# A change to a kernel

A Trainium2 kernel in Tile for eight cores. Each change is traced through the code before it is run; then its result is given, and at the end why.

## The inputs

From the reference program:

~~~python
D_MODEL = 2048
BATCH = 1
SEQ = 512
DEPTH = 1
MEM_LEN = 256
HEAD_DIM = 64
A_WIDTH = 3 * D_MODEL // 8
A_HEADS = A_WIDTH // HEAD_DIM
A_PATTERNS = ((128, 1), (512, 4), (2048, 16))
B_WIDTH = D_MODEL // 4
B_HEADS = B_WIDTH // HEAD_DIM
BLOCK_Q = 128
C_HEADS = 4
C_VW = 3 * D_MODEL // 8
C_DV = C_VW // C_HEADS
C_DK = C_DV // 2
C_KW = C_HEADS * C_DK
C_GATE_RANK = 16
C_GATE_TAU = 16.0
C_CHUNK = 64
MIX_WIDTH = A_WIDTH + B_WIDTH + C_VW
PROJ_SPLITS = (A_WIDTH, A_WIDTH, A_WIDTH, B_WIDTH, B_WIDTH, B_WIDTH, B_HEADS, C_KW, C_KW, C_VW, C_VW, C_GATE_RANK)
PROJ_WIDTH = sum(PROJ_SPLITS)
CROSS_HEADS = 4
CROSS_DH = 128
CROSS_WIDTH = CROSS_HEADS * CROSS_DH
D_FF = ((8 * D_MODEL // 3 + 127) // 128) * 128
CONV_W = 3
REL_BUCKETS = 32
REL_MAX_DIST = 2048
EPS = 1e-6
kernel_name = 'hybrid_dilated_fox_gla_block'
_drawn_inputs = setup_float32
def setup_float32(seed: int = 0) -> dict:
    key = jax.random.key(0)
    ks = jax.random.split(key, 21)
    def nrm(k, shape, scale):
        return jax.random.normal(k, shape, jnp.float32) * scale
    def gain(k, shape):
        return 1.0 + 0.05 * jax.random.normal(k, shape, jnp.float32)
    return {
        'x': nrm(ks[0], (BATCH, SEQ, D_MODEL), 1.0),
        'mem': nrm(ks[1], (BATCH, MEM_LEN, D_MODEL), 1.0),
        'rel_table': nrm(ks[2], (REL_BUCKETS, A_HEADS), 0.5),
        'mem_norm': gain(ks[3], (D_MODEL,)),
        'norm_final': gain(ks[4], (D_MODEL,)),
        'norm_mix': gain(ks[5], (DEPTH, D_MODEL)),
        'w_in': nrm(ks[6], (DEPTH, D_MODEL, PROJ_WIDTH), D_MODEL ** -0.5),
        'f_bias': 3.0 + nrm(ks[7], (DEPTH, B_HEADS), 0.1),
        'c_gate_w2': nrm(ks[8], (DEPTH, C_GATE_RANK, C_KW), C_GATE_RANK ** -0.5),
        'c_gate_b': nrm(ks[9], (DEPTH, C_KW), 0.1),
        'c_norm': gain(ks[10], (DEPTH, C_DV)),
        'w_out': nrm(ks[11], (DEPTH, MIX_WIDTH, D_MODEL), MIX_WIDTH ** -0.5),
        'norm_cross': gain(ks[12], (DEPTH, D_MODEL)),
        'w_cq': nrm(ks[13], (DEPTH, D_MODEL, CROSS_WIDTH), D_MODEL ** -0.5),
        'w_ckv': nrm(ks[14], (DEPTH, D_MODEL, 2 * CROSS_WIDTH), D_MODEL ** -0.5),
        'w_co': nrm(ks[15], (DEPTH, CROSS_WIDTH, D_MODEL), CROSS_WIDTH ** -0.5),
        'norm_ffn': gain(ks[16], (DEPTH, D_MODEL)),
        'w_up': nrm(ks[17], (DEPTH, D_MODEL, 2 * D_FF), D_MODEL ** -0.5),
        'conv_w': nrm(ks[18], (DEPTH, CONV_W, D_FF), CONV_W ** -0.5),
        'conv_b': nrm(ks[19], (DEPTH, D_FF), 0.02),
        'w_down': nrm(ks[20], (DEPTH, D_FF, D_MODEL), D_FF ** -0.5),
    }
def setup_float32(seed=0):
    import zlib
    import numpy as np
    out = dict(_drawn_inputs(seed))
    spreads = {}
    factors = {'mem_norm': 7.73,
     'f_bias': 54.48,
     'c_gate_b': 3.45,
     'c_norm': 2.95,
     'norm_cross': 8.0,
     'conv_b': 36.901,
     'norm_ffn': 8.0}
    for name, (base, spread) in spreads.items():
        noise = np.random.default_rng([zlib.crc32(name.encode()), seed]).standard_normal(out[name].shape)
        drawn = base * np.exp(spread * noise) if base else spread * noise
        out[name] = __import__('jax').numpy.asarray(drawn.astype(out[name].dtype))
    for name, factor in factors.items():
        out[name] = (out[name] * factor).astype(out[name].dtype)
    return out
def setup_inputs():
    return {k: jnp.asarray(v).astype(jnp.bfloat16) for k, v in setup_float32(0).items()}
~~~

## The kernel

This version passes the check below. Parts that the changes do not touch are left out, as marked.

~~~python
import math
import numpy as np
import ml_dtypes
import concourse.bass as bass
from concourse import mybir
G = 2
S, D, KT = 512, 2048, 16
R = S // G
NB = R // 128
NCH = R // 64
RO = R // 8
EPS = 1e-6
# ... lines 13 to 16 left out
BF = mybir.dt.bfloat16
HF = mybir.dt.float16
F32 = mybir.dt.float32
# ... lines 20 to 30 left out
def _bucket(dist):
    d = np.maximum(dist, 1).astype(np.float32)
    large = 16 + (np.log(d / 16) / math.log(2048 / 16) * 16).astype(np.int32)
    return np.where(dist < 16, dist, np.minimum(large, 31)).astype(np.int32)
def _bias_tables():
    t = np.zeros((3, 34, 640), np.float32)
    t[:, 32] = NEG
    for n, top in enumerate((511, 383, 511)):
        for u in range(639):
            d = top - u
            if 0 <= d < S:
                c = int(d <= 128) + int(d % 4 == 0) + int(d % 16 == 0)
                if c:
                    t[n, _bucket(np.array([d]))[0], u] = 1.0
                    hi = np.float32(ml_dtypes.bfloat16(math.log(c)))
# ... lines 46 to 48 left out
class Plan:
    HOP = 0.12
    def __init__(self):
        self.free = {}
        self.flags = {}
        self.slots = {}
        self.ready = 0.0
        self.last = None
        self.queue = []
        self.dma = 0.0
        self.bias = 0.0
    def issue(self, engine, cost, latency=0.0):
        start = max(self.free.get(engine, 0.0), self.ready + (self.HOP if self.last != engine else 0.0))
# ... lines 62 to 69 stand in the diff
            self.dma = max(self.dma, at) + cost
            if f:
                self.flags[f] = self.dma + 2.0
            if f and f == flag:
                break
    def eta(self, flag):
        if flag in self.flags:
            return self.flags[flag]
        t = self.dma
        for at, cost, f in self.queue:
            t = max(t, at) + cost
            if f == flag:
                return t + 2.0
        return None
    def send(self, cost):
        t = self.ready + 0.8
        self.drain(t + 1.0)
        self.dma = max(self.dma, t) + cost
        return self.dma + 1.5
    def add(self, flag, at=None):
        self.flags[flag] = self.ready if at is None else at
    def spawn(self, gen):
        self.threads.append([self.ready, self.last, gen, None, 0.0])
    def run(self, *gens):
        self.threads = threads = [[0.0, None, *(g if isinstance(g, tuple) else (0.0, g))] for g in gens]
        threads[:] = [[t, e, g, None, bias] for t, e, bias, g in threads]
        while threads:
            best = key = None
            for t in threads:
                blocked, at = t[3], t[0]
                if blocked is not None:
# ... lines 101 to 103 left out
                    else:
# ... lines 105 to 107 left out
                        at = max(at, *etas)
                now = self.free.get("PE", 0.0)
                k = ((max(at, now) if t[4] > 0 else at + t[4]), t[4]) if at <= now else (at, t[4])
                if best is None or k < key:
                    best, key = t, k
            assert best is not None, [t[3] for t in threads]
            if isinstance(best[3], tuple):
                for f in best[3]:
                    if f not in self.flags:
                        self.drain(0.0, f)
                best[0] = max([best[0]] + [self.flags[f] for f in best[3]])
            self.ready, self.last, best[3] = best[0], best[1], None
# ... lines 120 to 124 left out
            best[0], best[1] = self.ready, self.last
            if isinstance(r, float):
                best[0] = max(best[0], r)
            elif r is not None:
                best[3] = r
class Engine:
    def __init__(self, real, name, plan):
        self._real, self._name, self._plan = real, name, plan
    def __getattr__(self, op):
# ... lines 134 to 136 left out
        def call(*a, **k):
# ... lines 138 to 143 left out
            if self._name == "PE":
                cost = max(n * 0.52e-3 * (4 if op == "matmul" and k["rhs"].dtype == F32 else 1), 0.03)
            elif self._name == "ACT":
                cost, latency = 0.1 + n * 0.84e-3, 0.12
            elif self._name == "POOL":
                cost = 0.1 + n * 1.1e-3
            else:
                src = k.get("in_", k.get("in0", a[1] if len(a) > 1 else None))
                fast = op in ("tensor_copy", "tensor_scalar") and src.space != bass.MemoryType.PSUM
                cost = 0.07 + n * (0.55e-3 if fast else 1.04e-3)
            self._plan.issue(self._name, cost, latency)
# ... lines 155 to 159 left out
def _kernel(tc, ins, outs):
    nc = tc.nc
    F = Plan()
    pool, sync = nc.gpsimd, nc.sync
    pe, dve, act = Engine(nc.tensor, "PE", F), Engine(nc.vector, "DVE", F), Engine(nc.scalar, "ACT", F)
    gp = Engine(nc.gpsimd, "POOL", F)
# ... lines 166 to 171 stand in the diff
    causal_c = nc.inline_tensor(causal.astype(bf16), name="causal_c")
    triu_c = nc.inline_tensor(np.triu(np.ones((64, 64), np.float32)), name="triu_c")
    sel_np = np.zeros((4, 64, 8), np.float32)
    for m in range(4):
        sel_np[m, :, 2 * m:2 * m + 2] = 1.0
    sel_c = nc.inline_tensor(sel_np, name="sel_c")
# ... lines 178 to 181 left out
    const_guard, cp = enter("const", "left")
    wq_guard, wqp = enter("wq", "left")
    pb_guard, pb = enter("attn", "left")
    pa_guard, p1 = enter("proj", "right")
    psum_guard = tc.psum_pool(name="ps", bufs=1)
    pp = psum_guard.__enter__()
    COUNT = {"big": 3, "att": 3, "gla": 2}
    F.slots = {t: [0.0] * n for t, n in COUNT.items()}
    F.slots.update({t: [0.0] for t in ("cross",)})
    def plain(tag, shape, dt, name):
        return pp.tile(shape, dt, tag=tag, bufs=COUNT[tag], name=name)
    def slot(tag, shape, dt, name):
# ... lines 194 to 197 left out
        if t > F.ready:
            F.ready = t
# ... lines 200 to 209 left out
    def glp(shape, dt=F32, name="gla"):
        return slot("gla", shape, dt, name)
    def give(tag):
        F.slots[tag].append(F.ready)
    def wait(*flags):
        if not all(f in F.flags for f in flags):
            yield flags
        F.ready = max([F.ready] + [F.flags[f] for f in flags])
    def until(t):
        if t > F.ready:
            yield float(t)
# ... lines 221 to 225 left out
    def enter_exchange(stream, outs, sems):
        aps = [t[:] for t in outs]
        with tc.collective(replica_groups=GROUPS, shared_outs=aps, sems=sems, stream=stream) as cc:
            cc.wait_entry_barrier(synchronizes=aps)
        return [cc, list(cc.sems)]
    ALL, EACH = dict(repeat="R p f -> S p R f"), dict(rearrange="R p S f -> S p R f")
    def send(block, cost, *parts):
        cc, slots = block
# ... lines 234 to 238 left out
        return F.send(cost)
    def gather(block, dst, src):
        return send(block, size(dst[:]) * 2 / 0.36e6, (dst, src[:], ALL))
# ... lines 242 to 245 left out
    def copy(e, out, in_, scale=None):
        if e is act:
            act.activation(out, in_, ACTF.Copy, scale=1.0 if scale is None else scale)
        elif scale is None:
            dve.tensor_copy(out, in_)
        else:
            dve.tensor_scalar(out=out, in0=in_, scalar1=scale, scalar2=None, op0=ALU.mult)
    wT = [p1.tile([128, KT, 128], BF, name=f"wT{i}") for i in range(3)]
    wT.append(p1.tile([128, KT, 112], BF, name="wT3"))
    wT.append(p1.tile([128, KT, 97], BF, name="wT4"))
    wRc = p1.tile([128, KT, 192], BF, name="wRc")
    O_QA, O_KA, O_VA, O_QB, O_KB, O_VB, O_F = 0, 768, 1536, 2304, 2816, 3328, 3840
    O_CQ, O_CK, O_CV, O_CR, O_GL = 3848, 4232, 4616, 5384, 6152
    ident = cp.tile([128, 128], HF, name="ident")
    identb = p1.tile([128, 128], BF, name="identb")
    grows = cp.tile([32, 128], BF, name="grows")
    gcols = cp.tile([128, 4, KT], BF, name="gcols")
    gains = {n: gcols[:, i, :] for i, n in enumerate(("norm_mix", "mem_norm", "norm_cross", "norm_ffn"))}
    side_t = wqp.tile([128, 2, D], BF, tag="w_co0", bufs=1, name="side")
# ... lines 265 to 267 left out
    pid = sync.partition_id()
    apid = act.partition_id()
    pair = pid // 2
    for b in range(4):
        e, i = ((sync, pid), (act, apid))[b % 2]
        e.dma_start(out=xo[16 * b:16 * b + 16, :], in_=ins["x"][0, bass.ds(i * 16 + b * 128, 16), :])
    sync.dma_start(out=side[64:96, :], in_=ins["mem"][0, bass.ds(pid * 32, 32), :])
    act.dma_start(out=identb[:], in_=identb_c[:, :])
    act.dma_start(out=gains["norm_mix"], in_=ins["norm_mix"][0].rearrange("(p k) -> p k", k=KT))
    act.preload_act_table_set(TABLE)
    act.dma_start(out=gains["mem_norm"], in_=ins["mem_norm"].rearrange("(p k) -> p k", k=KT))
    for i, n in enumerate(("norm_cross", "norm_ffn")):
# ... lines 280 to 293 stand in the diff
    col(wT[3], 96, 16, slice(O_GL, O_GL + 16), "w3")
    col(wT[4], 0, 96, bass.ds(pair * 96 + O_CK, 96))
    qA = pb.tile([64, S], HF, name="qA")
    kA = pb.tile([128, S], HF, name="kA")
    qH = pb.tile([128, G, R // 2], HF, name="qH")
# ... lines 299 to 301 left out
    Cc = [pb.tile([97, R + 1], F32, name=f"Cc{g}") for g in range(G)]
    states = pb.tile([96, G * NCH + 1, 96], F32, name="states")
    eAB = [pb.tile([128, 8, R], HF, name=f"eAB{g}") for g in range(G)]
    eC = [pb.tile([96, 8, R], HF, name=f"eC{g}") for g in range(G)]
# ... lines 306 to 312 stand in the diff
    a2a = [cp.tile([128, 8, 2 * RO], HF, name=f"a2a{g}") for g in range(G)]
    a_outs = [t[:] for t in (*xg, xm, kvT, *ssaC, *eC, *eAB, *eH, *a2a)]
    a_block = tc.collective(replica_groups=GROUPS, shared_outs=a_outs, sems=32, stream="a")
    acc = a_block.__enter__()
    xa = [acc, list(acc.sems)]
# ... lines 318 to 320 left out
    rel = cp.tile([34, 2], BF, name="rel")
    dve.memset(rel[:], 1.0)
    oh = [pb.tile([34, 640], BF, tag=t, bufs=1, name="oh") for t in ("sg", "osb")]
    fb_b = cp.tile([128, 1], BF, name="fb_b")
    cw2 = cp.tile([16, 96], BF, name="cw2")
    cgb_b = cp.tile([96, 1], BF, name="cgb_b")
    cn_bc = cp.tile([64, 96], BF, name="cn_bc")
    cmask = pb.tile([128, 512], BF, name="cmask")
    triu = cp.tile([64, 64], F32, name="triu")
    sel = cp.tile([64, 8], F32, name="sel")
    with nc.allow_non_contiguous_dma(reason="small vectors"):
        pool.dma_start(out=rel[0:32, 0:1], in_=ins["rel_table"][:, bass.ds(ppid, 1)])
        pool.dma_start(out=rel[0:32, 1:2], in_=ins["rel_table"][:, bass.ds(ppair + 8, 1)])
        pool.dma_start(out=oh[0][:], in_=onehot_c[0, :, :])
        pool.dma_start(out=oh[1][:], in_=onehot_c[bass.ds(phalf + 1, 1), :, :].rearrange("a p r -> (a p) r"))
        pool.dma_start(out=ident[:], in_=ident_c[:, :])
        pool.dma_start(out=cw2[:], in_=ins["c_gate_w2"][0, :, bass.ds(ppair * 96, 96)])
        pool.dma_start(out=cgb_b[:], in_=ins["c_gate_b"][0, bass.ds(ppair * 96, 96)].unsqueeze(1))
        pool.dma_start(out=fb_b[:], in_=ins["f_bias"][0:1, bass.ds(ppid, 1)].to_broadcast([128, 1]))
        pool.dma_start(out=triu[:], in_=triu_c[:, :])
        pool.dma_start(out=cmask[:], in_=causal_c[:, :])
        pool.dma_start(out=cn_bc[:], in_=ins["c_norm"][0:1, bass.ds(phalf * 96, 96)].to_broadcast([64, 96]))
        pool.dma_start(out=sel[:], in_=sel_c[bass.ds(ppair, 1), :, :].rearrange("a p r -> (a p) r"))
    acc.wait_entry_barrier(synchronizes=a_outs)
    a_block.__exit__(None, None, None)
    onesb = cp.tile([128, 128], BF, name="onesb")
    dve.memset(onesb[:], 1.0)
    eps_t = cp.tile([128, 1], F32, name="eps_t")
    dve.memset(eps_t[:], EPS)
    onesf = cp.tile([128, 128], F32, name="onesf")
    dve.memset(onesf[:], 1.0)
    fb = cp.tile([128, 1], F32, name="fb")
    cgb = cp.tile([96, 1], F32, name="cgb")
    toe = [pb.tile([128, 512], F32, name=f"toe{h}") for h in range(2)]
    pidv = dve.partition_id()
    halfv = pidv % 2
    halfa = apid % 2
    w_cq = wqp.tile([128, KT, 512], BF, name="w_cq")
# ... lines 359 to 366 stand in the diff
        col(wRc, 96, 96, bass.ds(pid * 96 + O_CR, 96), "wc", after)
        col(wT[2], 0, 64, bass.ds(pid * 64 + O_QB, 64))
        col(wT[2], 64, 64, bass.ds(pid * 64 + O_KB, 64), "w2")
        for t, o in ((0, O_QA), (1, O_KA)):
            col(wT[t], 0, 64, bass.ds(pid * 64 + o, 64))
            col(wT[t], 64, 64, bass.ds(pair * 64 + (o + 512), 64), f"w{t}")
        yield from wait("toe_out")
        wRa = W["a"] = p1.tile([128, KT, 192], BF, tag="wRa", bufs=1, name="wRa")
        col(wRa, 0, 64, bass.ds(pid * 64 + O_VA, 64))
        col(wRa, 64, 64, bass.ds(pair * 64 + (O_VA + 512), 64))
        col(wRa, 128, 64, bass.ds(pid * 64 + O_VB, 64), "wa")
        bulk_load(wck, ins["w_ckv"][0].rearrange("(p k) c -> p k c", k=KT), 1.56, "wck")
        wout = ins["w_out"][0]
        bulk_load(woH[:], wout[512:768, :].rearrange("(r p) c -> p r c", p=64), 0.4)
        t = pb.tile([128, 2, 8, 256], BF, name="wo")
        bulk_load(t[0:64, 0], wout[0:512, :].rearrange("(r p) c -> p r c", p=64), 0.8)
        bulk_load(t[64:128, 0], wout[768:1280, :].rearrange("(r p) c -> p r c", p=64), 0.8)
        bulk_load(t[0:96, 1], wout[1280:2048, :].rearrange("(r p) c -> p r c", p=96), 1.2, "wo")
        wo["AB"], wo["C"] = t[:, 0], t[0:96, 1]
        yield from wait("sss0")
        for k in range(0, KT, 4):
            if k == CQ:
# ... lines 389 to 394 stand in the diff
            sync.dma_start(out=cws[20 + i:21 + i, 64:112], in_=src[bass.ds(pid * FC + 640, 48)].unsqueeze(0))
    def inv_sqrt(out, ss, n):
        act.activation(out, ss, ACTF.Ln, bias=eps_t[0:out.shape[0], :], scale=1.0 / n)
# ... lines 398 to 400 left out
    xv = [t[:].rearrange("p r (k b f) -> p k b r f", b=NB, f=16) for t in xg]
    def blocks(g):
        yield from wait(f"x{g}")
        for k in range(0, KT, 4):
            for b in range(NB):
                o = xc[g][:, k:k + 4, b, :].rearrange("p k (r f) -> p k r f", f=16)
# ... lines 407 to 412 stand in the diff
        junk2 = pb.tile([96, D // 2], BF, tag="sbuf_s", bufs=3, name="junk2")
        ss = pb.tile([96, 4], F32, name="ss")
        act.activation(junk[:], side[:, 0:D // 2], ACTF.Square, accum_out=ss[:, 0:1])
        dve.tensor_tensor_reduce(out=junk2[:], in0=side[:, D // 2:D], in1=side[:, D // 2:D], scale=1.0, scalar=0.0,
                                 op0=ALU.mult, op1=ALU.add, accum_out=ss[:, 1:2])
# ... lines 418 to 420 left out
        dve.tensor_scalar(out=dg[:, 0, :], in0=identb[0:96, 0:96], scalar1=ss[:, 3:4], scalar2=None, op0=ALU.mult)
        dve.scalar_tensor_tensor(out=dg[:, 1, :], in0=identb[0:96, 0:96], scalar=ss[:, 3:4], in1=dg[:, 0, :],
                                 op0=ALU.mult, op1=ALU.subtract)
        ps = []
        for hk in range(2):
# ... lines 426 to 429 left out
            ps.append(p)
        def out(n, halves, gain):
            t = pb.tile([128, KT, 32], HF, tag="pT", bufs=3, name="xn0")
            w = KT // len(halves)
            dst = (*xg, xm)[n]
            for i, p in enumerate(halves):
                k = slice(i * w, i * w + w)
                dve.tensor_tensor(out=t[:, k, :], in0=p, in1=gains[gain][:, k].unsqueeze(2).to_broadcast([128, w, 32]), op=ALU.mult)
                part = slice(i * w * 32, (i + 1) * w * 32)
                F.add(f"x{n}" if i + 1 == len(halves) else f"x{n}a",
                      send(xa, 2.9 / len(halves), (dst[:, :, part], t[:, k, :].rearrange("p k f -> p (k f)"), ALL)))
# ... lines 441 to 446 stand in the diff
        yield from own_rows()
        gt = yield from glp([128, 32], BF, name="gp")
        pe.transpose(gt[:], grows[:], identb[:32, :32])
        dve.tensor_copy(gcols[:, 2:4, :].rearrange("p g k -> p (g k)"), gt[:])
        give("gla")
# ... lines 452 to 455 left out
                pe.matmul(p[:, k, :], lhsT=sidek[:, k, :], rhs=dg[:, h, 64:96], start=(h == 0), stop=(h == 1))
        yield
# ... lines 458 to 464 stand in the diff
            for c0 in (0, 320):
                ps = yield from glp([1, 320], name="vecp")
                pe.matmul(ps[:], lhsT=rel[:, h:h + 1], rhs=oh[h][:, c0:c0 + 320], start=True, stop=True)
                dve.tensor_copy(vec[:, c0:c0 + 320], ps[:])
                give("gla")
            v = vec
            src = bass.AP(tensor=v.tensor, offset=v.offset + 127, ap=[list(v.ap[0]), [-1, 128], [1, 512]])
            pool.dma_start(out=toe[h][:], in_=src)
            yield
        F.add("toe", F.ready + 6.0)
        F.add("toe_out", 0.0)
# ... lines 476 to 487 left out
    def rproj(b, w, n):
        yield from wait(f"xc{b // NB}")
        yield from wait(f"w{w}")
        ps = yield from big([128, n], name="rp")
        for k in range(KT):
            pe.matmul(ps[:], lhsT=xc[b // NB][:, k, b % NB, :], rhs=W[w][:, k, :], start=(k == 0), stop=(k == KT - 1))
# ... lines 494 to 496 left out
    def proj_cq(g):
        st = sts[g]
        ps = yield from tproj(g, 3, 112)
        def evacuate():
# ... lines 501 to 507 left out
            F.add(f"gate{g}")
# ... lines 509 to 563 left out
    def gates(g):
        st = sts[g]
        yield from wait(f"gate{g}", f"ck{g}", *([f"f{g - 1}"] if g else []))
        gate = yield from glp([96, R], name="gate")
        pe.matmul(gate[:], lhsT=cw2[:], rhs=st["glT"][:], start=True, stop=True)
        yield
        gm = st["gm"]
        ga = pb.tile([97, R], F32, tag="ga", bufs=1, name="ga")
        dve.tensor_scalar(out=gm[0:96, :], in0=gate[:], scalar1=cgb[:], scalar2=None, op0=ALU.add)
        give("gla")
        yield
        act.activation(ga[:], gm[:], ACTF.Abs)
        act.activation(ga[:], ga[:], ACTF.Exp, scale=-1.0)
        act.activation(ga[:], ga[:], ACTF.Ln, bias=1.0)
        yield
        dve.scalar_tensor_tensor(out=gm[:], in0=gm[:], scalar=0.0, in1=ga[:], op0=ALU.min, op1=ALU.subtract)
        C = Cc[g]
        if g:
            dve.tensor_copy(C[:, 0:1], Cc[g - 1][:, R:R + 1])
        dve.tensor_tensor_scan(out=C[:, 1:R + 1], data0=onesf[0:97, 0:1].to_broadcast([97, R]), data1=gm[:],
                               initial=C[:, 0:1], op0=ALU.mult, op1=ALU.add)
        yield
        cs = slice(g * R, g * R + R)
        hi = pb.tile([1, R], HF, tag="chi", bufs=1, name="chi")
        dve.tensor_copy(hi[:], C[96:97, 1:R + 1])
        dve.tensor_copy(kB[64:65, cs], hi[:])
        dve.tensor_tensor(out=kB[96:97, cs], in0=C[96:97, 1:R + 1], in1=kB[64:65, cs], op=ALU.subtract)
        F.add(f"f{g}")
    def gla(g):
# ... lines 593 to 618 left out
        at = yield from glp([64, NCH, 64], name="atp")
# ... lines 620 to 634 left out
        yield from wait(*[f"rc{g * NB + j}" for j in range(NB)])
# ... lines 636 to 645 left out
        gp.tensor_tensor(out=sg[:], in0=sg[:], in1=r, op=ALU.mult)
        gp.tensor_tensor(out=sg[:], in0=sg[:], in1=cn_bc[:].unsqueeze(1).to_broadcast([64, NCH, 96]), op=ALU.mult)
# ... lines 648 to 674 left out
        sent = gather(xa, ssa, ss)
        F.add(f"sss{g}")
        gp.tensor_tensor(out=osb[:], in0=osb[:], in1=sg[:], op=ALU.mult)
# ... lines 678 to 695 left out
    def soft_attn(q, k, nk, bias, vcol, dst, last, flag, pT):
# ... lines 697 to 721 left out
        def values():
# ... lines 723 to 729 left out
            F.add(flag)
# ... lines 731 to 733 left out
    def probs(g, n):
# ... lines 735 to 738 left out
        if not pts:
            pts.append(p1.tile([128, 5, 4, 128], HF, tag="xc0", bufs=1, name="pTs"))
# ... lines 741 to 745 left out
    def attn_b(g, j):
        b = g * NB + j
        yield from wait(f"p2{g}", f"f{g}")
        mix_tiles(g)
        nk = 128 * (b + 1)
        yield from soft_attn(qB[:, b * 128:(b + 1) * 128], kB[:, 0:nk], nk,
                             cmask[:, 384 - 128 * b:384 - 128 * b + nk], 128, mAB[g][64:128, j * 128:(j + 1) * 128], b,
                             f"ab{g}{j}", lambda: probs(g, j))
    def attn_a(g, j):
        b = g * NB + j
        yield from wait(f"p0{g}", f"p1{g}", "toe")
        mix_tiles(g)
        nk = 128 * (b + 1)
        yield from soft_attn(qA[:, b * 128:(b + 1) * 128], kA[0:64, 0:nk], nk,
                             toe[0][:, 384 - 128 * b:384 - 128 * b + nk], 0, mAB[g][0:64, j * 128:(j + 1) * 128], b,
                             f"aa{g}{j}", lambda: probs(g, 2 + j))
    def attn_h(g):
        yield from wait(f"p0{g}", f"p1{g}", "toe")
        mix_tiles(g)
        nk = 256 * (g + 1)
        yield from soft_attn(qH[64:128, g, :], kA[64:128, 0:nk], nk,
                             toe[1][:, 256 - 256 * g:256 - 256 * g + nk], 64, mH[g][:], g * NB + 1,
                             f"ah{g}", lambda: probs(g, 4))
    def chain(*gens):
# ... lines 770 to 776 stand in the diff
        F.add(f"ms{g}")
    Vm = cp.tile([128, 2, 4, 128], HF, name="Vm")
    def memory_kv():
        yield from wait("x2", "wck")
        ps = yield from big([128, 256], name="kvps")
        for k in range(KT):
            pe.matmul(ps[:], lhsT=wck[:, k, :], rhs=xmv[:, k], start=(k == 0), stop=(k == KT - 1))
            if k % 4 == 3:
                yield
        F.add("kvmm")
        def evacuate():
            yield
            kvs = cp.tile([128, 256], HF, name="kvs")
            copy(pick(), kvs[:], ps[:])
            give("big")
            yield from wait("ms0", "msC0")
            F.add("kv", gather(xa, kvT, kvs))
        F.spawn(evacuate())
    xoT = cp.tile([128, KT, 64], BF, name="xoT")
    def own_rows():
        ps = yield from att([128, KT, 64], BF, name="xop")
# ... lines 798 to 802 left out
    def values_mem():
        yield from wait("kv")
        for mb in range(2):
            tp = yield from att([128, 4, 128], HF, name="vtp")
            for h in range(4):
                pe.transpose(tp[:, h, :], kvT[:, 4 + h, mb * 128:(mb + 1) * 128], ident[:])
            yield
            copy(pick(), Vm[:, mb, :, :], tp[:])
            give("att")
            yield
        F.add("Vm")
    xres = [cp.tile([128, KT, RO], F32, name=f"xres{g}") for g in range(G)]
    q4 = cp.tile([128, 4, 160], HF, name="q4")
# ... lines 816 to 862 left out
    def gained(g, gain, tag, bufs=1):
# ... lines 864 to 866 left out
    def cross(g):
# ... lines 868 to 895 left out
        st = cp.tile([128, 4], F32, tag="crst", bufs=1, name="crst")
        dve.tensor_reduce(out=st[:, 0:1], in_=sp[:], op=ALU.max, axis=AX.X, negate=True)
        yield
        p = cp.tile([128, 256], HF, tag="crp", bufs=1, name="crp")
# ... lines 900 to 903 left out
        dve.tensor_scalar(out=p[:], in0=p[:], scalar1=st[:, 2:3], scalar2=None, op0=ALU.mult)
# ... lines 905 to 909 left out
        pT = cp.tile([128, 2, 128], HF, tag="crpT", bufs=1, name="crpT")
# ... lines 911 to 913 left out
        op = yield from att([128, 4, RO], name="crop")
        for h in range(4):
            for mb in range(2):
                pe.matmul(op[:, h, :], lhsT=Vm[:, mb, h, :], rhs=pT[:, mb, h * RO:(h + 1) * RO], start=(mb == 0), stop=(mb == 1))
        yield
        oT = cp.tile([128, 4, RO], HF, tag="croT", bufs=1, name="croT")
# ... lines 920 to 923 left out
        dp_ = yield from att([128, KT, RO], name="codp")
        for c in range(KT):
            for h in range(4):
                pe.matmul(dp_[:, c, :], lhsT=w_co[h // 2][:, h % 2, c * 128:(c + 1) * 128], rhs=oT[:, h, :], start=(h == 0), stop=(h == 3))
# ... lines 928 to 934 left out
        xg = gained(g, "norm_ffn", "xn")
# ... lines 936 to 938 left out
        try:
            next(rb_gen)
        except StopIteration as e:
# ... lines 942 to 948 stand in the diff
            dve.tensor_tensor(out=t[:, k], in0=xg[:, k], in1=rb.unsqueeze(1).to_broadcast([128, w, RO]), op=ALU.mult)
            F.add((f"x2{g}a", f"x2{g}")[i], send(xb[0], 1.45, (ex[g][:, :, i * w * RO:(i + 1) * w * RO],
                                                             t[:, k].rearrange("p k f -> p (k f)"), ALL)))
        give("cross")
    def split_residual(g):
# ... lines 954 to 963 stand in the diff
        n = 5 * i + t if t < 5 else 20 + i
        return cw[:, n:n + 1]
    def taps():
        yield from wait("wcq")
        ps = yield from glp([128, 24], BF, name="cwp")
        pe.transpose(ps[:], cws[:], identb[:24, :24])
        yield
        dve.tensor_copy(cw[:], ps[:])
        give("gla")
        F.add("taps")
    def consts():
        yield from wait("sx1")
        pool.memset(qB[64:97, :], 0.0)
        pool.memset(kB[64:97, :], 0.0)
        pool.memset(qB[64:65, :], -1.0)
        pool.memset(qB[96:97, :], -1.0)
        pool.memset(Cc[0][:, 0:1], 0.0)
        pool.memset(states[:, 0, :], 0.0)
        dve.tensor_copy(fb[:], fb_b[:])
        dve.tensor_copy(cgb[:], cgb_b[:])
        yield
    ORDER = (((proj_cq, None), (proj_ck, None), (proj_rc, 0), (proj_rc, 1), 2, 0, 1, (proj_ra, 0), (proj_ra, 1)),
             ((proj_cq, None), (proj_ck, None), (proj_rc, 0), (proj_rc, 1), 2, 0, 1, (proj_ra, 0), (proj_ra, 1)))
    def project(g):
        for step in ORDER[g]:
            if step in (0, 1, 2):
                yield from proj_a(g, step)
            else:
                proj, b = step
                yield from (proj(g) if b is None else proj(g * NB + b))
        F.add(f"g{g}")
    def out(g, part):
        yield from wait(*((f"mix{g}", f"opc{g}") if part else (f"mixC{g}", "wo", *([f"op{g - 1}"] if g else []))))
        yield from out_proj(g, part)
# ... lines 998 to 1008 stand in the diff
        pe.matmul(warm[:], lhsT=onesb[:], rhs=onesb[:], start=True, stop=True)
    guards = {}
    def load_co():
        nonlocal w_co
        yield from wait("kvmm", "ms0", "msC0")
        w_co = [wqp.tile([128, 2, D], BF, tag=f"w_co{h}", bufs=1, name=f"w_co{h}") for h in range(2)]
# ... lines 1015 to 1052 stand in the diff
        halo = fp.tile([128, 6, 2], F32, name="halo")
        dve.memset(halo[:], 0.0)
        nf_bc = fp.tile([128, 256], BF, name="nf_bc")
        pool.dma_start(out=nf_bc[:], in_=ins["norm_final"][bass.ds(ppid * 256, 256)].unsqueeze(0).to_broadcast([128, 256]))
# ... lines 1057 to 1065 stand in the diff
            if k == KT // 2:
                yield from wait(f"x2{g}")
            pe.matmul(ps, lhsT=w[:, k, :], rhs=x[:, k], start=(k == 0), stop=(k == KT - 1))
            if k % 4 == 3:
                yield
    def ffn_up(g, tiles):
        x = ex[g][:].rearrange("p r (k b f) -> p k b r f", b=NB, f=16)
        for t in tiles:
            yield from wait(f"wu{t // 2}" if t < 5 else "wum")
            if t < 5:
                ps = yield from big([128, 2, R], name="up")
                c = slice(t % 2 * 128, t % 2 * 128 + 128)
                yield from up_mm(g, ps[:, 0, :], wG[t // 2][:, :, c], x)
                yield from up_mm(g, ps[:, 1, :], wV[t // 2][:, :, c], x)
                gate, val = ps[:, 0, :], ps[:, 1, :]
            else:
# ... lines 1082 to 1094 stand in the diff
            dve.tensor_copy(gs[lo:hi, 0:2], halo[lo:hi, t, :])
            act.copy(gs[lo:hi, 2:R + 2], gate)
            yield
            c1 = fp.tile([128, R], F32, tag="c1", bufs=2, name="c1")
            dve.tensor_scalar(out=c1[lo:hi, :], in0=gs[lo:hi, 0:R], scalar1=tap(0, t)[lo:hi],
                              scalar2=tap(3, t)[lo:hi], op0=ALU.mult, op1=ALU.add)
            dve.scalar_tensor_tensor(out=c1[lo:hi, :], in0=gs[lo:hi, 1:R + 1], scalar=tap(1, t)[lo:hi], in1=c1[lo:hi, :],
                                     op0=ALU.mult, op1=ALU.add)
            dve.scalar_tensor_tensor(out=c1[lo:hi, :], in0=gs[lo:hi, 2:R + 2], scalar=tap(2, t)[lo:hi], in1=c1[lo:hi, :],
                                     op0=ALU.mult, op1=ALU.add)
            dve.tensor_copy(halo[lo:hi, t, :], gs[lo:hi, R:R + 2])
            yield
            sl = fp.tile([128, R], F32, tag="sl", bufs=2, name="sl")
            dve.tensor_scalar(out=sl[lo:hi, :], in0=c1[lo:hi, :], scalar1=-40.0, scalar2=None, op0=ALU.max)
            act.activation(sl[lo:hi, :], sl[lo:hi, :], ACTF.Exp, scale=-1.0)
            act.activation(sl[lo:hi, :], sl[lo:hi, :], ACTF.Ln, bias=1.0)
            act.activation(sl[lo:hi, :], sl[lo:hi, :], ACTF.Exp, scale=-1.0)
# ... lines 1112 to 1123 stand in the diff
        yield from until(sent)
        ps = yield from glp([128, NB, 256], HF, name="slabp")
        dv = d[:].rearrange("p r (t b q) -> p t b r q", t=2, b=NB)
        dc = fp.tile([128, 2, NB, 8, 16], HF, tag="slabc", bufs=1, name="slabc")
# ... lines 1128 to 1130 left out
        for t in range(2):
            for b in range(NB):
                pe.transpose(ps[:, b, t * 128:(t + 1) * 128], dc[:, t, b].rearrange("p r q -> p (r q)"), ident[:])
        yield
        s = fp.tile([128, NB, 256], F32, name=f"slab{g}")
        act.copy(s[:], ps[:])
        give("gla")
        slab[g] = s
        F.add(f"slab{g}")
    def ffn_down(g):
        for _ in range(NB):
# ... lines 1142 to 1156 stand in the diff
        F.add(f"down{g}")
    def tail(g, j, ps):
        z = fp.tile([128, 256], F32, tag="fz", bufs=2, name="fz")
        yf = fp.tile([128, 129], F32, tag="y", bufs=2, name="y")
        y = yf[:, 0:128].bitcast(BF)
        junk = fp.tile([128, 256], F32, tag="fjunk", bufs=2, name="fjunk")
# ... lines 1163 to 1165 left out
        dve.tensor_tensor(out=y, in0=z[:], in1=nf_bc[:], op=ALU.mult)
        yield
        ye = yes[g][j]
        yield from until(send(xcx[0], 1.5, (ye, yf[:], ALL)))
        tot = fp.tile([128, 2], F32, tag="ftot", bufs=2, name="ftot")
# ... lines 1171 to 1175 left out
        o = ye[:, :, 0:128].bitcast(BF)
        for r in range(0, 8, 4):
            dve.tensor_scalar(out=o[:, r:r + 3, :], in0=o[:, r:r + 3, :], scalar1=tot[:, 1:2], scalar2=None, op0=ALU.mult)
# ... lines 1179 to 1181 left out
    def run_tails(j):
        for g in range(G):
            yield from wait(f"down{g}{j}")
            yield from tail(g, j, dps[g][j])
    dps = [[], []]
    def residuals():
        yield from wait("x20", "dn")
# ... lines 1189 to 1196 stand in the diff
~~~

## The check

Each version is built for the chip and then run in the instruction-level simulator with its race detector on. The run must end, and the outputs must be finite and agree with the reference within bounds. A version can fail by a data race, a semaphore race, a deadlock, NaN or inf, wrong values, a read of memory that it has not written, or a refusal by the build. The simulator fills memory that was never written with NaN and refuses most reads of bytes that still belong to an earlier tile. Tile gives a tile its slot at its first write; tiles of one tag take their slots in the order in which the code first writes them, while other ready work may be reordered; a deadlock over slots is found when the kernel is built.

## Change 1, to the kernel above

~~~diff
--- before.py
+++ after.py
@@ -62,8 +62,8 @@
         self.free[engine] = start + cost
         self.ready = start + cost + latency
         self.last = engine
-    def load(self, cost, flag=None):
-        self.queue.append((self.ready, cost, flag))
+    def load(self, cost, flag=None, at=None):
+        self.queue.append((self.ready if at is None else at, cost, flag))
     def drain(self, until, flag=None):
         while self.queue and (flag or max(self.dma, self.queue[0][0]) <= until):
             at, cost, f = self.queue.pop(0)
@@ -166,6 +166,7 @@
     bf16 = ml_dtypes.bfloat16
     onehot_c = nc.inline_tensor(_bias_tables(), name="onehot_c")
     eye = np.eye(128, dtype=np.float32)
+    odd_c = nc.inline_tensor(np.repeat(np.eye(2, dtype=np.float32)[:, None], 48, 1), name="odd_c")
     ident_c = nc.inline_tensor(eye.astype(np.float16), name="ident_c")
     identb_c = nc.inline_tensor(eye.astype(bf16), name="identb_c")
     causal = np.where(np.arange(512)[None, :] <= np.arange(128)[:, None] + 384, 0.0, NEG).astype(np.float32)
@@ -280,14 +281,14 @@
         act.dma_start(out=grows[i * KT:(i + 1) * KT, :], in_=ins[n][0].rearrange("(k p) -> k p", p=128))
     F.dma = 4.4
     bulk = []
-    def bulk_load(out, in_, cost=1.56, flag=None, after=None):
+    def bulk_load(out, in_, cost=1.56, flag=None, after=None, at=None):
         i = sync.dma_start(out=out, in_=in_)
         depth = 3 if len(bulk) < 20 else 2
         for dep in ([bulk[-depth]] if len(bulk) >= depth else []) + ([after] if after is not None else []):
             tc.add_manual_dep(i.ins, dep.ins.name, mybir.DependencyInfo(
                 mybir.DependencyClass.Sync, mybir.DependencyReason.DATA), reason="bulk loads")
         bulk.append(i)
-        F.load(cost, flag)
+        F.load(cost, flag, at)
     def col(t, lo, n, src, flag=None, after=None):
         bulk_load(t[:, :, lo:lo + n], w_in[:, :, src], max(0.9, n * 1.46 / 64), flag, after)
     col(wT[3], 0, 96, bass.ds(pair * 96 + O_CQ, 96))
@@ -306,7 +307,7 @@
     eH = [pb.tile([64, 8, R // 2], HF, name=f"eH{g}") for g in range(G)]
     woH = pb.tile([64, 4, 256], BF, name="woH")
     ssaC = [pb.tile([64, 8, NCH], F32, name=f"ssaC{g}") for g in range(G)]
-    xg = [p1.tile([128, 8, KT * RO], HF, name=f"xg{g}") for g in range(G)]
+    xg = [wqp.tile([128, 8, KT * RO], HF, name=f"xg{g}") for g in range(G)]
     xc = [p1.tile([128, KT, NB, 128], HF, tag=f"xc{g}", bufs=1, name=f"xc{g}") for g in range(G)]
     xm = wqp.tile([128, 8, KT * 32], HF, tag="w_co1", bufs=1, name="xm")
     kvT = cp.tile([128, 8, 256], HF, name="kvT")
@@ -359,8 +360,8 @@
     wo, W = {}, {"c": wRc}
     CQ = 8
     def loads():
-        yield from wait("x1")
-        after = xa[0].last_trigger
+        yield from wait("sx1")
+        after = triggers[0]
         with nc.allow_non_contiguous_dma(reason="one gate column"):
             col(wT[4], 96, 1, bass.ds(pid + O_F, 1), "w4", after)
         col(wRc, 0, 96, bass.ds(pid * 96 + O_CV, 96), None, after)
@@ -389,6 +390,7 @@
                 yield from wait("ms0", "msC0")
             bulk_load(w_cq[:, k:k + 4, :], ins["w_cq"][0].rearrange("(k p) c -> p k c", p=128)[:, k:k + 4, :],
                       1.56, "wcq" if k == 12 else None)
+        sync.dma_start(out=odd[:], in_=odd_c[bass.ds(pid % 2, 1), :, :].rearrange("a p r -> (a p) r"))
         for i in range(4):
             src = ins["conv_w"][0, i] if i < 3 else ins["conv_b"][0]
             sync.dma_start(out=cws[5 * i:5 * i + 5, :], in_=src[bass.ds(pid * FC, 640)].rearrange("(t p) -> t p", p=128))
@@ -407,6 +409,7 @@
                 gp.tensor_copy(o, xv[g][:, k:k + 4, b])
             yield
         F.add(f"xc{g}")
+    triggers = []
     def prep():
         yield from until(6.4)
         junk = pb.tile([96, D // 2], BF, tag="sbuf_s", bufs=3, name="junk")
@@ -441,6 +444,7 @@
         for n in range(2):
             out(n, [p[:, :, n * 32:n * 32 + 32] for p in ps], "norm_mix")
             F.add(f"sx{n}")
+            triggers.append(xa[0].last_trigger)
             yield
         give("att")
         give("att")
@@ -458,7 +462,7 @@
         out(2, [p[:]], "mem_norm")
         give("att")
     def toeplitz():
-        yield from wait("x0")
+        yield from wait("gate1")
         vecs = p1.tile([1, 2, 640], F32, tag="wRa", bufs=1, name="vec")
         for h in range(2):
             vec = vecs[:, h, :]
@@ -770,7 +774,7 @@
         for g in gens:
             yield from g
     def attention(g):
-        return [chain(attn_h(g), attn_b(g, 1)), attn_a(g, 0), chain(attn_b(g, 0), attn_a(g, 1))]
+        return [chain(attn_b(g, 1), attn_b(g, 0), attn_h(g)), attn_a(g, 0), attn_a(g, 1)]
     def send_mix(g):
         yield from wait(f"ab{g}0", f"ab{g}1", f"aa{g}0", f"aa{g}1", f"ah{g}")
         F.add(f"mix{g}", send(xa, 1.9, (eAB[g], mAB[g][:], ALL), (eH[g], mH[g][:], ALL)))
@@ -942,7 +946,7 @@
             rb = e.value
         yield
         t = cp.tile([128, KT, RO], HF, tag="x2T", bufs=2, name="x2T")
-        yield from wait("fu")
+        yield from wait("exb")
         w = KT // 2
         for i in range(2):
             k = slice(i * w, i * w + w)
@@ -954,10 +958,11 @@
         h = fp.tile([128, 8, 2 * RO], HF, tag="x2src", bufs=2, name="x2src")
         act.copy(h[:].rearrange("p r (t f) -> p (r t) f", t=2), xres[g][:])
         return x2s[g], exchange(xcx[0], x2s[g], h)
-    ex = {}
+    ex = xg
     xb, xcx, xd, x2s = [None], [None], [None], []
     fpool = [None]
     cws = cp.tile([24, 128], BF, name="cws")
+    odd = cp.tile([48, 2], F32, name="odd")
     cw = cp.tile([128, 24], F32, name="cw")
     dve.memset(cws[:], 0.0)
     def tap(i, t):
@@ -998,11 +1003,11 @@
         F.add(f"op{g}" if part else f"opc{g}")
     def ffn():
         yield from wait("x20a")
-        yield from ffn_up(0, range(6))
+        yield from ffn_up(0, TILES[0])
         yield from wait("x21a")
-        yield from ffn_up(1, range(1))
+        yield from ffn_up(1, TILES[1][:1])
         yield from ffn_down(0)
-        yield from ffn_up(1, range(1, 6))
+        yield from ffn_up(1, TILES[1][1:])
         yield from ffn_down(1)
     warm = plain("big", [128, 128], F32, "warm")
     for _ in range(24):
@@ -1015,38 +1020,45 @@
         for k in range(4):
             bulk_load(w_co[k // 2][:, k % 2, :], ins["w_co"][0].rearrange("(k p) c -> p k c", p=128)[:, k, :],
                       1.56, "wco" if k == 3 else None)
+    def open_ffn():
+        yield from wait("g0", "g1", "xc0", "xc1")
+        xb[0] = enter_exchange("b", ex, 4)
+        F.add("exb")
     def switch_up():
         nonlocal wV, wG, wM
         yield from wait("g0", "g1", "kvmm", "taps", "ab10", "ab11", "aa10", "aa11", "ah1")
         pa_guard.__exit__(None, None, None)
         guards['fu'], fu = enter("ffu", "right", reuse_waits="tile")
-        for g in range(G):
-            ex[g] = fu.tile([128, 8, KT * RO], HF, name=f"ex{g}")
-        xb[0] = enter_exchange("b", [ex[0], ex[1]], 4)
         COLS = ((0, 256), (256, 256), (512, 128))
-        wG, wV = [], []
-        for c, n in COLS:
-            wG.append(fu.tile([128, KT, n], BF, name=f"wG{c}"))
-            wV.append(fu.tile([128, KT, n], BF, name=f"wV{c}"))
-        wM = fu.tile([128, KT, 112], BF, name="wM")
+        wG, wV = [None] * 3, [None] * 3
+        wM = None
+        for w, c in ((wG, 0), (wV, 0), (wG, 2), (wV, 1), (None, 0), (wG, 1), (wV, 2)):
+            if w is None:
+                wM = fu.tile([128, KT, 112], BF, name="wM")
+            else:
+                w[c] = fu.tile([128, KT, COLS[c][1]], BF, name=f"wu{c}")
         w_up = ins["w_up"][0].rearrange("(k p) c -> p k c", p=128)
         dve.memset(wM[:, :, 48:64], 0.0)
         for i, (c, n) in enumerate(COLS):
             for w, o in ((wG, FF), (wV, 0)):
                 for k in range(0, KT, 8):
                     bulk_load(w[i][:, k:k + 8, :], w_up[:, k:k + 8, bass.ds(pid * FC + (o + c), n)], 1.56,
-                              f"wu{i}" if w is wV and k else None)
+                              f"wu{i}" if w is wV and k else None, at=F.flags["p11"] + 3.0 if i == 0 else None)
         bulk_load(wM[:, :, 0:48], w_up[:, :, bass.ds(pid * FC + 640, 48)], 1.1)
         bulk_load(wM[:, :, 64:112], w_up[:, :, bass.ds(pid * FC + (FF + 640), 48)], 1.1, "wum")
         F.add("fu")
     def switch_down():
-        nonlocal fp, wD, wDm, halo, nf_bc, ea
+        nonlocal fp, wD, wDm, amm, ep, halo, nf_bc, ea
         yield from wait("op0", "op1", "a2a0", "a2a1", "Vm", "wo")
         pb_guard.__exit__(None, None, None)
         guards['dn'], fp = enter("dn", "left", reuse_waits="tile")
         wD = fp.tile([128, 8, 5, 256], BF, name="wD")
-        wDm = fp.tile([48, 8, 256], BF, name="wDm")
-        ea = [fp.tile([128 if t < 5 else 48, 8, R], BF, name=f"ea{t}") for t in range(6)]
+        wDm = fp.tile([112, 4, 256], BF, name="wDm")
+        dve.memset(wDm[32:64], 0.0)
+        amm = fp.tile([112, R], BF, name="amm")
+        dve.memset(amm[32:64], 0.0)
+        ep = fp.tile([112, 4, R], BF, name="ep")
+        ea = [fp.tile([128 if t < 5 else 112, 8, R], BF, name=f"ea{t}") for t in range(6)]
         x2s.extend(fp.tile([128, 8, 2 * RO], HF, name=f"x2slab{g}") for g in range(G))
         yes.extend([fp.tile([128, 8, 129], F32, name=f"ye{g}{j}") for j in range(NB)] for g in range(G))
         xcx[0] = enter_exchange("c", [*ea, *x2s, *yes[0], *yes[1]], 12)
@@ -1057,9 +1069,10 @@
         wdn = ins["w_down"][0].rearrange("(r q) c -> r q c", q=FC)
         for r in range(8):
             bulk_load(wD[:, r, :, :], wdn[r, 0:640, :].rearrange("(t p) c -> p t c", p=128), 1.0)
-        bulk_load(wDm[:], wdn[:, 640:688, :].rearrange("r p c -> p r c"), 0.6, "wd")
+        for a in range(2):
+            bulk_load(wDm[64 * a:64 * a + 48], wdn[a:8:2, 640:688, :].rearrange("r p c -> p r c"), 0.4, "wd" if a else None)
         F.add("dn")
-    wV = wG = wM = w_co = fp = wD = wDm = halo = nf_bc = ea = None
+    wV = wG = wM = w_co = fp = wD = wDm = amm = ep = halo = nf_bc = ea = None
     yes = []
     def up_mm(g, ps, w, x):
         for k in range(KT):
@@ -1082,13 +1095,15 @@
                 ps = yield from big([112, R], name="upm")
                 yield from up_mm(g, ps[:], wM[:], x)
                 gate, val = ps[64:112, :], ps[0:48, :]
-            post[6 * g + t] = (g, t, gate, val)
+            post[g, t] = gate, val
             F.add(f"up{g}{t}")
+    TILES = ((0, 1, 2, 3, 4, 5), (0, 1, 2, 3, 5, 4))
     post = {}
     def ffn_act(half):
         for n in range(half, 12, 2):
-            yield from wait(f"up{n // 6}{n % 6}", "dn")
-            g, t, gate, val = post[n]
+            g, t = n // 6, TILES[n // 6][n % 6]
+            yield from wait(f"up{g}{t}", "dn")
+            gate, val = post[g, t]
             m, lo = (128, 0) if t < 5 else (48, 64)
             hi = lo + m
             gs = fp.tile([128, R + 2], F32, tag="gs", bufs=2, name="gs")
@@ -1112,12 +1127,23 @@
             yield
             sv = fp.tile([128, R], F32, tag="sv", bufs=2, name="sv")
             dve.tensor_tensor(out=sv[0:m, :], in0=c1[lo:hi, :], in1=sl[lo:hi, :], op=ALU.mult)
-            am = fp.tile([m, R], BF, tag=f"am{m}", bufs=2, name="am")
-            dve.tensor_tensor(out=am[:], in0=val, in1=sv[0:m, :], op=ALU.mult)
+            if t < 5:
+                am = fp.tile([128, R], BF, tag="am", bufs=2, name="am")
+                dve.tensor_tensor(out=am[:], in0=val, in1=sv[0:m, :], op=ALU.mult)
+            else:
+                am = amm
+                for a in range(2):
+                    dve.scalar_tensor_tensor(out=am[64 * a:64 * a + 48, :], in0=val, scalar=odd[0:48, a:a + 1], in1=sv[0:m, :],
+                                             op0=ALU.mult, op1=ALU.mult)
             give("big")
             if g:
                 yield from wait("down0")
-            F.add(f"ea{g}{t}", gather((xcx, xd)[g][0], ea[t], am))
+            sent = gather((xcx, xd)[g][0], ea[t], am)
+            if t == 5:
+                yield from until(sent)
+                pairs = ea[5][:].rearrange("p (m a) f -> p m a f", a=2)
+                gp.tensor_tensor(out=ep[:], in0=pairs[:, :, 0], in1=pairs[:, :, 1], op=ALU.add)
+            F.add(f"ea{g}{t}", None if t == 5 else sent)
     slab = {}
     def residual(g):
         d, sent = split_residual(g)
@@ -1142,15 +1168,17 @@
             t = yield from att([128, 256], name="down")
             dps[g].append(t)
         yield from wait("wd")
-        for t, j in [(t, j) for t in range(3) for j in range(NB)] + [(t, j) for j in range(NB) for t in range(3, 6)]:
+        order = TILES
+        T = order[g]
+        for t, j in [(t, j) for t in T[:3] for j in range(NB)] + [(t, j) for j in range(NB) for t in T[3:]]:
             yield from wait(f"ea{g}{t}")
-            for r in range(8):
-                pe.matmul(dps[g][j][:], lhsT=ea[t][:, r, j * 128:(j + 1) * 128],
+            for r in range(8 if t < 5 else 4):
+                pe.matmul(dps[g][j][:], lhsT=(ea[t] if t < 5 else ep)[:, r, j * 128:(j + 1) * 128],
                           rhs=wD[:, r, t, :] if t < 5 else wDm[:, r, :],
-                          start=(t == 0 and r == 0), stop=(t == 5 and r == 7))
+                          start=(t == 0 and r == 0), stop=(t == order[g][-1] and r == 7 - 4 * (t == 5)))
                 if r % 4 == 3:
                     yield
-            if t == 5:
+            if t == order[g][-1]:
                 F.add(f"down{g}{j}")
         if g == 0:
             xd[0] = enter_exchange("d", ea, 6)
@@ -1189,8 +1217,8 @@
         yield from residual(0)
         yield from wait("x21")
         yield from residual(1)
-    F.run(prep(), consts(), taps(), load_co(), loads(), toeplitz(), blocks(0), blocks(1), project(0), (4.0, project(1)), (2.0, memory_kv()),
-          out(0, 0), out(0, 1), (5.0, out(1, 0)), out(1, 1), (6.0, ffn()), *attention(0), gla(0), send_mix(0), values_mem(), switch_up(), (-20.0, cross(0)), *attention(1), gla(1), gates(0), gates(1),
+    F.run(prep(), consts(), taps(), load_co(), open_ffn(), loads(), toeplitz(), blocks(0), blocks(1), project(0), (4.0, project(1)), (2.0, memory_kv()),
+          out(0, 0), out(0, 1), (5.0, out(1, 0)), out(1, 1), (6.0, ffn()), *attention(0), gla(0), send_mix(0), values_mem(), switch_up(), cross(0), *attention(1), gla(1), gates(0), gates(1),
           send_mix(1), cross(1), switch_down(), ffn_act(0), ffn_act(1), residuals(), run_tails(0), run_tails(1))
     for gd in (guards["dn"], guards["fu"], psum_guard, wq_guard, const_guard):
         gd.__exit__(None, None, None)
~~~

### Trace

1. The diff, in order.
 - `Plan.load` and `bulk_load`: new `at`, planner arithmetic only.
 - `odd_c`: constant of shape (2,48,2).
 - `xg`: moves from `p1` to `wqp`.
 - `loads`: starts at "sx1", with `triggers[0]` as dependency; adds the `odd` DMA.
 - `toeplitz`: waits "gate1" instead of "x0".
 - `attention`: chains reordered.
 - `cross`: waits "exb"; `ex = xg`.
 - `ffn`, `TILES`: group 1 runs tiles 0,1,2,3,5,4.
 - `open_ffn`: opens exchange "b" early.
 - `switch_up`: the `ex` tiles go; weight tiles are made in a new order with new names.
 - `switch_down`: `wDm` [112,4,256], `amm`, `ep`, `ea[5]` on 112 partitions.
 - `ffn_act`, `ffn_down`: paired sixth tile.

2. `triggers`. `prep` runs `out(0)`, `F.add("sx0")`, then the append; after that `out(1)` and `F.add("sx1")`. When "sx1" exists, `triggers[0]` exists. `F.flags["p11"]` is read after `wait(... "aa10" ...)`, and `attn_a(1,0)` waits "p11" first, so the key is present.

3. Space of `xg`. One tile is 8·16·32·2 = 8192 bytes per partition, two make 16 KiB. The left side gains 16 KiB and `p1` loses 16 KiB; later `ffu` loses the 16 KiB of the old `ex`. Every phase sums as before. In `dn`, `wDm` goes from 4096 to 2048 bytes, `ep` adds 2048, `amm` adds 512, and the two `am48` buffers (1024) go. It is 512 bytes smaller.

4. Can exchange "b" overwrite `xg` while it is still read? `open_ffn` waits "xc0" and "xc1", set after the copies in `blocks` have been issued, and `cc.wait_entry_barrier(synchronizes=aps)` covers those tiles. `cross` waits "exb" before sending. Sends per group are two, total four, matching `enter_exchange("b", ex, 4)`. The local `xg` in `cross` does not touch the outer `ex`. Closed by the barrier line.

5. The paired tile. `odd` holds row `pid % 2` of the identity on 48 partitions. For core 3 column 0 is 0 and column 1 is 1, so `amm[0:48]` is zero and `amm[64:112]` is data. Rows 48–63 come from `dve.memset(amm[32:64], 0.0)`. The instruction has one PSUM input (`val`), and both SBUF inputs start at partition 0. Slots 2 and 3 add into `ep[:, 1]`: core 2 in rows 0–47, core 3 in 64–111. `wDm[64a:64a+48]` takes `wdn[a:8:2]`, so index 1 is r = 2 and r = 3. Rows 48–63 of `wDm` are zeroed. Values agree.

6. GpSimd adds `ea[5]` slots in SBUF only; no PSUM operand, which the Trainium skill forbids for that engine. Before group 1 gathers, "down0" follows `enter_exchange("d", ea, 6)`, whose barrier covers `ea`, and the add was issued before "ea05". The twelve "c" slots are 6+2+4, as passed.

7. `ffn_down` flags. Group 0 ends at t=5: `r == 7 - 4` = 3, the last of four. Group 1 ends at t=4: r = 7. `start` falls on t=0, r=0 in both. `ffn_act` halves: half 1 does group 0 tiles 1,3,5, half 0 does 0,2,4; neither needs "down0" until n=6 or 7. No cycle there.

8. Toeplitz delay. `oh` sits in `pb` under tags "sg" and "osb", one buffer each. Its last reads are the `rhs=oh[h]...` matmuls, now issued after "gate1". `gla(0)` uses `sg` and `osb`, presumably tiles of those tags. Could `gla(0)` write `sg` before those matmuls are issued, with PE work behind it? Its printed wait is "rc0", "rc1", which does not itself require "gate1". The planner's order and the allocation lines are left out, so this stays a possibility and not a finding.

9. Weight tiles. Before, names were `wG0`, `wG256`, `wG512` and `wV0`, `wV256`, `wV512`: six distinct ones. Now the loop has `w[c] = fu.tile([128, KT, COLS[c][1]], BF, name=f"wu{c}")` for both `w is wG` and `w is wV`. The six calls give wu0, wu0, wu2, wu1, wu1, wu2: each name twice, without a `tag`. Do the pairs share a slot? Tiles made without `tag=` or `offset=` take their name as tag, and tiles of one tag share `bufs` slots. The passing code fits this: untagged list tiles that live together (`xg{g}`, `Cc{g}`, `ye{g}{j}`, `wT{i}`) all get distinct names. The buffer count of `enter` is in left-out lines, but `bufs=1` is the style and one slot per former weight name was enough.

10. Run the pair wu0 with one slot. `bulk_load(w[i]...)` with i=0 first writes `wG[0]`, two DMAs, so it takes the slot. Next `wV[0]` is first written and needs that slot released, which means after the last access to `wG[0]`. That access is the matmul for t=1 of group 1. On PE, tile 0 of group 0 runs `up_mm` on `wG[0]`, then `up_mm` on `wV[0]`. The second reads data whose load waits for `wG[0]` to be released, and the releasing matmul comes after it in the same in-order matmul stream. The wait goes round: load of `wV[0]` → last `wG[0]` matmul → earlier `wV[0]` matmul → load of `wV[0]`. wu1 and wu2 repeat it. Two buffers would remove the cycle; nothing printed gives them.

11. Remaining places. `attention` now starts a chain with `attn_b(g,1)`, which waits "p2" and "f"; the passing version already started `attn_b(g,0)` on the same flags in another chain. `wM` has its own name, and its columns 48–63 are zeroed. `amm` is one tile rewritten for group 1 while its first gather reads it; Tile orders that write after the read.

12. Weighing. The arithmetic of the paired tile, the reuse of `xg` and the semaphore counts all hold. The fault that does not depend on the schedule is the doubled name in step 9, closing a slot cycle found when the kernel is built; step 8 would be the same kind of failure. The doubt is whether a repeated name alone makes the tiles share a single slot. The forecast is a deadlock.

Verdict before the run: it deadlocks (chance of passing: 35 in 100).

### Result

The version deadlocked.

~~~text
concourse.bass_interp.DeadlockException: Deadlock detected!
Tile wu0_1394 (needed by I-1403, InstDMACopy from kernel.py::285) is waiting for a slot of tag 'wu0' (without tag= or offset=, a tile's tag is its name) of pool 'ffu' (bufs=1); all of that tag's slots are held by wu0_1393.
If the tiles on a line above must be live at the same time, raise bufs= for their tag or give some of them another tag.
Core 0, ins I-1404, InstDMACopy from kernel.py::285 deadlocked waiting for instruction I-1403, InstDMACopy from kernel.py::285 to start in instruction I-1404
Core 0, ins I-1405, InstDMACopy from kernel.py::285 deadlocked waiting for instruction I-1403, InstDMACopy from kernel.py::285 to complete in instruction I-1405
Core 0, ins I-1408, InstDMACopy from kernel.py::285 deadlocked waiting for instruction I-1407, InstDMACopy from /opt
~~~

## Trying a fix

Step 9 named this fault and step 10 its cycle. `wu0_1394` is the second `wu0` tile, `wV[0]`, whose load I-1403 wants the slot of tag `wu0` in pool `ffu` (bufs=1) that `wu0_1393`, `wG[0]`, holds. The names `wu1` and `wu2` repeat the slip.

~~~diff
--- before.py
+++ after.py
@@ -1037,5 +1037,5 @@
                 wM = fu.tile([128, KT, 112], BF, name="wM")
             else:
-                w[c] = fu.tile([128, KT, COLS[c][1]], BF, name=f"wu{c}")
+                w[c] = fu.tile([128, KT, COLS[c][1]], BF, name=f"w{'G' if w is wG else 'V'}{c}")
         w_up = ins["w_up"][0].rearrange("(k p) c -> p k c", p=128)
         dve.memset(wM[:, :, 48:64], 0.0)
~~~

Six distinct names give `wG[0]` to `wV[2]` a slot each, as before the change, so no load waits for a matmul behind its own reader. The weights take as much space as in the passing version, and `ffu` has lost the two `ex` tiles. A second fault may have been hidden: the late `toeplitz` against `sg` and `osb`, the early exchange on `xg`, or the paired tile. The traced counts and values of these hold, which outweighs that doubt. Chance of passing: 77 in 100.

The patched version passed the check.

The pass confirms that the doubled names were the fault and that the late `toeplitz`, the early exchange on `xg` and the paired tile hold in the check; the patched version was not run on a chip. The patch cures the fault: one name line changes, and the early exchange, tile orders and pairing all stay. It gives up no overlap and adds no ordering. Distinct `tag=` values on the same line would serve as well.

## Why change 1 failed

In Tile a tile made without `tag=` or `offset=` takes its name as its tag, and tiles of one tag share that tag's slots; the message states the first half of this rule and gives the slot count. Two such SBUF tiles of one pool that must be live together therefore need different names, different tags or more buffers. Before the change the prefixes `wG` and `wV` in the names kept the six weight tiles apart, although no line asked for it.

On a chip. The build stops while the instructions are being ordered, so no program exists and nothing reaches a chip.

The trace in hindsight. The forecast was right, and for the right cause: steps 9 and 10 decided it and hold. Step 3's "Every phase sums as before" fits the move of `xg` only: it leaves out `odd`, added to `cp`, and the slots that the doubled names merge in `ffu`. Step 9 took one buffer from style, since the `enter` lines are left out; the message settles it. Step 10's repeat for wu1 and wu2 follows from the code, while the printed message shows wu0 only. Step 8 guessed at left-out lines of `gla`; the patched version still has `yield from wait("gate1")` in `toeplitz`, so that suspicion is no deadlock.

To carry over. When a change rewrites how SBUF tiles of one pool made without `tag=` or `offset=` are named in a loop, list every resulting name: in Tile such a tile's name is its tag, so those of equal name share that tag's slots, and no more than `bufs` of them can be live at once.
